# A change to a kernel

A Trainium2 kernel in raw Bass. Each change is traced through the code before it is run; then its result is given, and at the end why.

## The inputs

From the reference program:

~~~python
D_MODEL = 1024
BATCH = 1
SEQ = 1024
DEPTH = 1
CHUNK = 64
N_META = 16
N_PAD = CHUNK - N_META
WINDOW = 128
WINDOW_CHUNKS = WINDOW // CHUNK
HEAD_DIM = 64
N_Q_HEADS = 8
N_KV_HEADS = 2
Q_PER_KV = N_Q_HEADS // N_KV_HEADS
ATTN_WIDTH = N_Q_HEADS * HEAD_DIM
KV_WIDTH = N_KV_HEADS * HEAD_DIM
POOL_WIDTH = D_MODEL // 2
POOL_WINDOWS = (2, 4, 8, 16)
N_POOL_GROUPS = len(POOL_WINDOWS)
POOL_GROUP = POOL_WIDTH // N_POOL_GROUPS
MAX_POOL = max(POOL_WINDOWS)
N_BRANCHES = 2
IN_WIDTH = ATTN_WIDTH + 2 * KV_WIDTH + POOL_WIDTH + N_BRANCHES * D_MODEL
REL_BUCKETS = 32
REL_MAX_DIST = 128
N_GROUPS = 4
EXPERTS_PER_GROUP = 4
N_EXPERTS = N_GROUPS * EXPERTS_PER_GROUP
TOP_K_INNER = 2
D_EXPERT = 256
EPS = 1e-6
NEG_INF = -1e30
kernel_name = "hybrid_swa_sink_pool_hmoe_block"
_drawn_inputs = setup_inputs
def setup_inputs(seed: int = 0) -> dict:
    key = jax.random.key(seed)
    ks = jax.random.split(key, 21)
    nrm = lambda k, shape, s: jax.random.normal(k, shape, jnp.float32) * s
    return {
        "x": nrm(ks[0], (BATCH, SEQ, D_MODEL), 1.0),
        "meta_tokens": nrm(ks[1], (N_META, D_MODEL), 1.0),
        "rel_bias": nrm(ks[2], (REL_BUCKETS, N_Q_HEADS), 0.5),
        "attn_norm_g": 1.0 + nrm(ks[3], (DEPTH, D_MODEL), 0.05),
        "w_in": nrm(ks[4], (DEPTH, D_MODEL, IN_WIDTH), D_MODEL ** -0.5),
        "b_in": nrm(ks[5], (DEPTH, IN_WIDTH), 0.02),
        "sinks": nrm(ks[6], (DEPTH, N_Q_HEADS), 1.0),
        "pool_w": nrm(ks[7], (DEPTH, N_POOL_GROUPS, POOL_GROUP, POOL_GROUP), POOL_GROUP ** -0.5),
        "pool_scale": 1.0 + nrm(ks[8], (DEPTH, POOL_WIDTH), 0.1),
        "w_attn_out": nrm(ks[9], (DEPTH, ATTN_WIDTH, D_MODEL), ATTN_WIDTH ** -0.5),
        "w_pool_out": nrm(ks[10], (DEPTH, POOL_WIDTH, D_MODEL), POOL_WIDTH ** -0.5),
        "w_o": nrm(ks[11], (DEPTH, D_MODEL, D_MODEL), D_MODEL ** -0.5),
        "ffn_norm_g": 1.0 + nrm(ks[12], (DEPTH, D_MODEL), 0.05),
        "w_router_group": nrm(ks[13], (DEPTH, D_MODEL, N_GROUPS), D_MODEL ** -0.5),
        "b_router_group": nrm(ks[14], (DEPTH, N_GROUPS), 0.01),
        "w_router_expert": nrm(ks[15], (DEPTH, D_MODEL, N_EXPERTS), D_MODEL ** -0.5),
        "b_router_expert": nrm(ks[16], (DEPTH, N_GROUPS, EXPERTS_PER_GROUP), 0.01),
        "w_gate": nrm(ks[17], (DEPTH, N_EXPERTS, D_MODEL, D_EXPERT), D_MODEL ** -0.5),
        "w_up": nrm(ks[18], (DEPTH, N_EXPERTS, D_MODEL, D_EXPERT), D_MODEL ** -0.5),
        "w_down": nrm(ks[19], (DEPTH, N_EXPERTS, D_EXPERT, D_MODEL), D_EXPERT ** -0.5),
        "final_norm_g": 1.0 + nrm(ks[20], (D_MODEL,), 0.05),
    }
def setup_inputs(seed=0):
    import zlib
    import numpy as np
    out = dict(_drawn_inputs(seed))
    spreads = {}
    factors = {'b_in': 2.845, 'sinks': 8.0, 'b_router_group': 5.399, 'b_router_expert': 6.189}
    for name, (base, spread) in spreads.items():
        noise = np.random.default_rng([zlib.crc32(name.encode()), seed]).standard_normal(out[name].shape)
        drawn = base * np.exp(spread * noise) if base else spread * noise
        out[name] = jnp.asarray(drawn.astype(out[name].dtype))
    for name, factor in factors.items():
        out[name] = (out[name] * factor).astype(out[name].dtype)
    return out
~~~

## The kernel

This version passes the check below. Parts that the changes do not touch are left out, as marked.

~~~python
from contextlib import ExitStack
import numpy as np
import concourse.bass as bass
from concourse import mybir
from concourse.alu_op_type import AluOpType as ALU
ACT = mybir.ActivationFunctionType
AX = mybir.AxisListType
F32 = mybir.dt.float32
F32R = mybir.dt.float32r
I32 = mybir.dt.int32
ds = bass.ds
P = 128
D = 1024
KT = D // P
SEQ = 1024
TT = SEQ // P
HALF = 512
CHUNK = 64
NCH = SEQ // CHUNK
META = 16
PAD = CHUNK - META
STREAM = CHUNK + SEQ
UCOLS = META + SEQ
WIDE = (0, 352, 696, UCOLS)
NHEADS, NKV, HD = 8, 2, 64
NQT = NHEADS // NKV
KEYS = 2 * CHUNK + META
POOL_WINDOWS = (2, 4, 8, 16)
BUCKETS, MAX_DIST = 32, 128
REL0 = 3 * CHUNK + META - 1
RELS = 272
ZP, ZK, ZV, ZQ = 0, 4, 5, 6
NPROJ = 10
NGATE = 2 * KT
NBLK = NPROJ + NGATE + KT
NG, EPG = 4, 4
NE = NG * EPG
DE = 256
SLOT = 128
MAXT = 32
NPK = 2 * TT
NR = NG + NE
LAST_GROUPS = ((0, 1), (1, 3), (3, 5), (5, 7), (7, 8))
EPS = 1e-6
NEG = -1e30
C_ID, C_ROW, C_LT, C_ONE, C_U16 = 0, 128, 256, 384, 512
C_THR = 768
C_J = 802
C_TOK = 835
C_W4 = 843
C_DUMP = 847
NCONST = 848
G_A, G_B, G_PS, G_SINK, G_RB = 0, 8, 34, 38, 42
G_B2 = G_RB + NR
NPARAM = G_B2 + NGATE
def bc(ap, axis, n):
    ap = ap.unsqueeze(axis)
    shape = list(ap.shape)
    shape[axis] = n
    return ap.broadcast_to(shape)
def after(eng, sem, value):
    if isinstance(value, int) and value <= 0:
        return
    eng.wait_ge(sem, value)
def build(nc, A, out):
    ctx = ExitStack()
    with ctx:
        base = 16512
        ctx.enter_context(nc.sbuf_tensor("arena", [P, 53200], F32))
        def at(name, shape, dt, off):
            return nc.alloc_sbuf_tensor_at(name, shape, dt, offset=base + off)
        def sem(name):
            return ctx.enter_context(nc.semaphore(name))
        U0 = 0
        W0 = U0 + 2 * KT * UCOLS * 4
        O0 = W0 + 24576
        Z0 = O0 + 32768
        T0 = Z0 + NPROJ * STREAM * 4
        C0 = T0 + 26624
        u_hi = at("u_hi", [P, KT, UCOLS], F32R, U0)
        u_lo = at("u_lo", [P, KT, UCOLS], F32R, U0 + KT * UCOLS * 4)
        raw = at("raw", [P, 2, 1024], F32, W0)
        w_hi = at("w_hi", [P, 2, 1024], F32R, W0 + 8192)
        w_lo = at("w_lo", [P, 2, 1024], F32R, W0 + 16384)
        x_in = at("x_in", [P, TT, D], F32, O0)
        u_tok = at("u_tok", [P, 4, D], F32, Z0)
        meta_in = at("meta_in", [META, D], F32, Z0 + 16384)
        meta_u = at("meta_u", [META, D], F32, Z0 + 20480)
        junk = at("junk", [P, D], F32, Z0 + 24576)
        meta_g = at("meta_g", [P, KT, META], F32, Z0 + 28672)
        z = at("z", [P, NPROJ, STREAM], F32, Z0)
        bias = at("bias", [P, 3, NQT, KEYS], F32, T0)
        prob = at("prob", [P, 2, NQT, KEYS], F32, T0 + 6912)
        q_bd = at("q_bd", [P, 2, NQT, P], F32, T0 + 11520)
        v_sl = at("v_sl", [P, 2, P], F32, T0 + 15616)
        v_tok = at("v_tok", [P, 2, P], F32, T0 + 16640)
        v_meta = at("v_meta", [META, P], F32, T0 + 17664)
        p_t = at("p_t", [P, 2, NQT * P], F32, T0 + 18176)
        p_tm = at("p_tm", [META, 2, NQT * P], F32, T0 + 22272)
        softs = at("softs", [P, 2, 8, NQT], F32, T0 + 26368)
        rel_sb = at("rel_sb", [NHEADS, RELS], F32, T0 + 18176)
        rel_w = at("rel_w", [BUCKETS, NHEADS], F32, T0 + 19328)
        rel_oh = at("rel_oh", [BUCKETS, RELS], F32, T0 + 19392)
        pool_a = at("pool_a", [P, UCOLS], F32, O0)
        pool_b = at("pool_b", [P, UCOLS], F32, O0 + 4160)
        o_hi = at("o_hi", [P, NQT, SEQ], F32R, O0)
        o_lo = at("o_lo", [P, NQT, SEQ], F32R, O0 + 16384)
        y_lo = at("y_lo", [P, NQT, SEQ], F32R, Z0)
        y_hi = at("y_hi", [P, NQT, SEQ], F32R, Z0 + NQT * STREAM * 4)
        M0 = Z0 + NQT * STREAM * 4 + 16384
        wo_raw = at("wo_raw", [P, KT, D], F32, M0)
        assert M0 + 32768 <= C0
        mix_hi = at("mix_hi", [P, KT, SEQ], F32R, U0)
        mix_lo = at("mix_lo", [P, KT, SEQ], F32R, U0 + 32768)
        wo_hi = at("wo_hi", [P, KT, D], F32R, O0)
        wo_lo = at("wo_lo", [P, KT, D], F32R, Z0)
        h = at("h", [P, TT, D], F32, M0)
        u2 = at("u2", [P, 2, D], F32, W0 + 8192)
# ... lines 119 to 151 left out
        cst = at("cst", [P, NCONST], F32, C0)
        par = at("par", [P, NPARAM], F32, C0 + 18304)
        pool_w = at("pool_w", [P, NQT, P], F32, C0 + 3648)
        sig = at("sig", [P, 2, SEQ], F32, C0 + 5696)
        gffn = at("gffn", [P, D], F32, C0 + 13888)
        st = at("st", [P, 8, TT + 1], F32, C0 + 17984)
        negsink = at("negsink", [P, NQT], F32, C0 + 18272)
        gates = at("gates", [P, MAXT + 1], F32, C0 + 5696)
        idx = at("idx", [P, MAXT + 1], I32, C0 + 5696 + 160)
        dest = at("dest", [P, MAXT + 1], I32, C0 + 5696 + 768)
        texp_i = at("texp_i", [1, MAXT + 2], I32, C0 + 5696 + 384)
        idx_s = at("idx_s", [P, 2], I32, C0 + 5696 + 576)
        dest_s = at("dest_s", [P, 2], I32, C0 + 5696 + 608)
        spare = at("spare", [P, 4], F32, C0 + 5696 + 704)
        gatew = at("gatew", [P, NPK], F32, C0 + 5696 + 640)
        junk2 = at("junk2", [P, D], F32, C0 + 5696 + 1024)
        ident = cst[:, C_ID:C_ID + P]
        bank = [ctx.enter_context(nc.psum_tensor(f"bank{i}{i + 1}", [P, 2, HALF], F32)) for i in range(0, 8, 2)]
        def bk(i):
            return bank[i // 2][:, i % 2, :]
        rel_d = nc.dram_tensor("rel_scratch", (CHUNK, NHEADS, RELS), F32, kind="Internal")
        u2_d = nc.dram_tensor("u2_scratch", (SEQ, D), F32, kind="Internal")
        sig_d = nc.dram_tensor("sig_scratch", (NGATE, P, SEQ), F32, kind="Internal")
        y_d = nc.dram_tensor("y_scratch", (2 * SEQ + P, D), F32, kind="Internal")
        consts_in, rest_in, relw_in = sem("consts_in"), sem("rest_in"), sem("relw_in")
        x_loaded = [sem(f"x_loaded{i}") for i in range(TT)]
        meta_loaded = sem("meta_loaded")
        blk_loaded = [sem(f"blk_loaded{i}") for i in range(2)]
        blk_hi, blk_lo = sem("blk_hi"), sem("blk_lo")
        sumsq, ms_ready, rt_ready, rstd_ready = sem("sumsq"), sem("ms_ready"), sem("rt_ready"), sem("rstd_ready")
        chain = sem("chain")
        u_scaled, u_turned, u_hi_ready, u_lo_ready = sem("u_scaled"), sem("u_turned"), sem("u_hi_ready"), sem("u_lo_ready")
        proj_done, proj_read0, proj_read1 = sem("proj_done"), sem("proj_read0"), sem("proj_read1")
        zeroed = sem("zeroed")
        pooled = sem("pooled")
        rel_mm, rel_copied, rel_stored, bias_in, bias_masked = (
            sem("rel_mm"), sem("rel_copied"), sem("rel_stored"), sem("bias_in"), sem("bias_masked"))
        vm_turned, vm_ready = sem("vm_turned"), sem("vm_ready")
        q_ready, v_ready = sem("q_ready"), sem("v_ready")
        scored, v_turned, v_copied = sem("scored"), sem("v_turned"), sem("v_copied")
# ... lines 192 to 224 left out
        sig_in, wo_in, wo_hi_ready, wo_lo_ready = sem("sig_in"), sem("wo_in"), sem("wo_hi_ready"), sem("wo_lo_ready")
        tiles_known, dest_copied = sem("tiles_known"), sem("dest_copied")
        spare_done = sem("spare_done")
        blk = ctx.enter_context(nc.Block())
        def pairs(eng, n, body):
            body(0, 0)
            body(1, 1)
            with eng.Fori(1, n // 2) as r:
                for s in range(2):
                    body(r * 2 + s, s)
        @blk.sync
        def _(sp):
            sp.dma_start(cst[:], A["consts"]).then_inc(consts_in, 16)
            for i in range(4):
                sp.dma_start(x_in[:, i, :], A["x"][i]).then_inc(x_loaded[i], 16)
            sp.dma_start(par[:], A["params"]).then_inc(consts_in, 16)
            for i in range(4, TT):
                sp.dma_start(x_in[:, i, :], A["x"][i]).then_inc(x_loaded[i], 16)
            sp.dma_start(meta_in[:], A["meta"]).then_inc(meta_loaded, 16)
            def load_block(src, m, s):
                after(sp, blk_hi, m - 1)
                after(sp, blk_lo, m - 1)
                sp.dma_start(raw[:, s, :], src).then_inc(blk_loaded[s], 16)
            load_block(A["w_seq"][0], 0, 0)
            load_block(A["w_seq"][1], 1, 1)
            sp.dma_start(rel_w[:], A["rel_bias"]).then_inc(relw_in, 16)
            sp.dma_start(rel_oh[:], A["rel_onehot"]).then_inc(relw_in, 16)
            sp.dma_start(pool_w[:], A["pool_w"]).then_inc(rest_in, 16)
            sp.dma_start(gffn[:], A["g_ffn"].partition_broadcast(P)).then_inc(rest_in, 16)
            sp.wait_ge(rel_copied, 1)
            sp.dma_start(rel_d.ap().rearrange("q h n -> h q n"), bc(rel_sb[:], 1, CHUNK)).then_inc(rel_stored, 16)
# ... lines 256 to 265 left out
            def load_blocks(a, b):
                with sp.Fori(a // 2, b // 2) as r:
                    for s in range(2):
                        load_block(A["w_seq"][ds(r * 2 + s, 1)].rearrange("o p n -> p (o n)"), r * 2 + s, s)
            load_blocks(2, NPROJ + NGATE + 2)
            sp.wait_ge(att_lo, NCH)
            sp.dma_start(wo_raw[:], A["w_o"].rearrange("k p n -> p k n")).then_inc(wo_in, 16)
            sp.dma_start(w_r[:], A["w_router"]).then_inc(rest_in, 16)
            load_blocks(NPROJ + NGATE + 2, NBLK)
            for i in range(TT):
# ... lines 276 to 282 left out
            def load_expert(j, s):
                e = sp.value_load(texp_i[0:1, ds(j, 1)], min_val=0, max_val=NE - 1)
                after(sp, gu_done, j - 1)
                sp.dma_start(w_gu[:, s, :, :], A["w_gu"][ds(e, 1)].rearrange("o p (k n) -> p (o k) n", k=KT)).then_inc(gu_in[s], 16)
                after(sp, down_done, j - 1)
                sp.dma_start(w_d[:, s, :, :], A["w_d"][ds(e, 1)].rearrange("o p (k n) -> p (o k) n", k=2)).then_inc(d_in[s], 16)
# ... lines 289 to 292 left out
                    load_expert(r * 2 + s, s)
            sp.wait_ge(down_done, more * 2 + 2)
            sp.dma_start(gfin[:], A["g_fin"].partition_broadcast(P)).then_inc(gfin_in, 16)
            for s in range(2):
                sp.wait_ge(y_stored[s], more * 16 + 16)
            for i in range(TT):
                sp.dma_start(y_g[:, i, :, :], y_d.ap()[0:2 * SEQ, :].rearrange("(c i p) n -> i p c n", c=2, i=TT)[i]).then_inc(yg_in[i], 16)
            for i in range(TT):
                sp.wait_ge(out_ready, i + 1)
                sp.dma_start(out[i], o_sb[:, i % 4, :]).then_inc(out_stored[i % 4], 16)
            for s in range(4):
                sp.wait_ge(out_stored[s], 16 * TT // 4)
        @blk.tensor
        def _(pe):
            mm = nc.tensor.matmul
            pe.wait_ge(consts_in, 32)
            n = 0
            for hf in range(2):
                for i in range(4):
                    pe.wait_ge(u_scaled, 4 * hf + i + 1)
                for k in range(KT):
                    after(pe, u_hi_ready, n - 1)
                    after(pe, u_lo_ready, n - 1)
                    for i in range(4):
                        last = nc.tensor.transpose(bk(n % 2)[:, i * P:(i + 1) * P], u_tok[:, i, k * P:(k + 1) * P], ident)
                    last.then_inc(u_turned, 1)
                    n += 1
            pe.wait_ge(meta_scaled, 1)
            for k in range(KT):
                last = nc.tensor.transpose(bk(2)[:, k * META:(k + 1) * META], meta_u[:, k * P:(k + 1) * P],
                                           cst[0:META, C_ID:C_ID + META])
            last.then_inc(u_turned, 1)
            pe.wait_ge(relw_in, 32)
            mm(bk(3)[0:NHEADS, 0:RELS], rel_w[:], rel_oh[:], start=True, stop=True).then_inc(rel_mm, 1)
            def product(dst, s, k, wk, cols, first, last_):
                hi, lo = wk
                wh, wl = w_hi[:, s, k * P:(k + 1) * P], w_lo[:, s, k * P:(k + 1) * P]
                mm(dst, wh, hi[:, cols], start=first, stop=False)
                mm(dst, wh, lo[:, cols], start=False, stop=False)
                return mm(dst, wl, hi[:, cols], start=False, stop=last_)
            pe.wait_ge(u_hi_ready, 17)
            pe.wait_ge(u_lo_ready, 17)
            pe.wait_ge(rel_copied, 1)
            def project(n, s):
                pe.wait_ge(blk_hi, n + 1)
                pe.wait_ge(blk_lo, n + 1)
                after(pe, proj_read0, n - 1)
                after(pe, proj_read1, n - 1)
                for k in range(KT):
                    w = (u_hi[:, k, :], u_lo[:, k, :])
                    for c in range(3):
                        last = product(bk(3 * s + c)[:, 0:WIDE[c + 1] - WIDE[c]], s, k, w, slice(WIDE[c], WIDE[c + 1]),
                                       k == 0, k == KT - 1)
                last.then_inc(proj_done, 1)
# ... lines 347 to 349 left out
            pe.wait_ge(zeroed, 1)
            nc.tensor.transpose(bk(5)[0:META, 0:P], z[:, ZV, PAD:CHUNK], ident).then_inc(vm_turned, 1)
            pe.wait_ge(vm_ready, 1)
            def scores(f, s):
                pe.wait_ge(q_ready, f * 2 + 2)
                after(pe, biased, f)
                for t in range(NQT):
                    dst = bk(t // 2)[:, (t % 2) * KEYS:(t % 2 + 1) * KEYS]
                    mm(dst[:, 0:2 * CHUNK], q_bd[:, s, t, :], z[:, ZK, ds(f * CHUNK, 2 * CHUNK)], start=True, stop=True)
                    last = mm(dst[:, 2 * CHUNK:KEYS], q_bd[:, s, t, :], z[:, ZK, PAD:CHUNK], start=True, stop=True)
                last.then_inc(scored, 1)
                pe.wait_ge(v_ready, f + 1)
                after(pe, v_copied, f)
                nc.tensor.transpose(bk(5)[:, 0:P], v_sl[:, s, :], ident).then_inc(v_turned, 1)
            def turn_probs(f, s):
                pe.wait_ge(probs, f + 1)
                after(pe, pt_ready, f)
                after(pe, ptm_ready, f)
                for t in range(NQT):
                    nc.tensor.transpose(bk(2)[:, t * P:(t + 1) * P], prob[:, s, t, 0:2 * CHUNK], ident)
                    last = nc.tensor.transpose(bk(3)[0:META, t * P:(t + 1) * P], prob[:, s, t, 2 * CHUNK:KEYS], ident)
                last.then_inc(p_turned, 1)
            def attend(f, s):
                pe.wait_ge(pt_ready, f + 1)
                pe.wait_ge(ptm_ready, f + 1)
                pe.wait_ge(v_copied, f + 1)
                after(pe, att_hi, f)
                after(pe, att_lo, f)
                mm(bk(4), v_tok[:, s, :], p_t[:, s, :], start=True, stop=False)
                mm(bk(4), v_meta[:], p_tm[:, s, :], start=False, stop=True).then_inc(attended, 1)
            def gate_half(f, s, c):
                pe.wait_ge(blk_hi, f + (NPROJ + 1))
                pe.wait_ge(blk_lo, f + (NPROJ + 1))
                after(pe, sig_half_ready, f * 2 + (c - 1))
                cols = slice(META + c * HALF, META + (c + 1) * HALF)
                for k in range(KT):
                    last = product(bk(6 + c), s, k, (u_hi[:, k, :], u_lo[:, k, :]), cols, k == 0, k == KT - 1)
                last.then_inc(gz_half_done, 1)
            def att_step(f, s, next_=True):
                if next_:
                    scores(f + 1, 1 - s)
                gate_half(f, s, 0)
                turn_probs(f, s)
                gate_half(f, s, 1)
                attend(f, s)
# ... lines 395 to 402 left out
            pe.wait_ge(pooled, 1)
            pe.wait_ge(rest_in, 32)
            for gi in range(NQT):
                after(pe, y_hi_ready, gi - 1)
# ... lines 407 to 415 left out
            def branch(ft, q):
                pe.wait_ge(blk_hi, ft + (NPROJ + NGATE + 1))
                pe.wait_ge(blk_lo, ft + (NPROJ + NGATE + 1))
                after(pe, mix_hi_ready, ft - 1)
                after(pe, mix_lo_ready, ft - 1)
                for b, (hi, lo) in enumerate(((o_hi, o_lo), (y_hi, y_lo))):
                    for t in range(NQT):
                        for c in range(2):
                            last = product(bk(4 * q + 2 * b + c), q, b * NQT + t, (hi[:, t, :], lo[:, t, :]),
                                           slice(c * HALF, (c + 1) * HALF), t == 0, t == NQT - 1)
                last.then_inc(branches, 1)
            pe.wait_ge(sig_half_ready, 2 * NGATE)
            pairs(pe, KT, branch)
            pe.wait_ge(rest_in, 48)
            def out_proj(i):
                after(pe, h_ready, i - 1)
# ... lines 432 to 445 left out
            def turn_u2(i):
                pe.wait_ge(u2_ready, i + 1)
                after(pe, u2t_ready, i)
                for k in range(KT):
                    last = nc.tensor.transpose(bk(4 + k // 4)[:, (k % 4) * P:(k % 4 + 1) * P], u2[:, i % 2, k * P:(k + 1) * P], ident)
                last.then_inc(u2_turned, 1)
            def route(i):
                pe.wait_ge(u2t_ready, i + 1)
                for k in range(KT):
                    last = mm(bk(6)[:, i * NR:(i + 1) * NR], u2_t[:, i % 2, k, :], w_r[:, k, :], start=k == 0, stop=k == KT - 1)
                last.then_inc(routed, 1)
# ... lines 457 to 473 left out
            def turn_x(j, s, r):
                pe.wait_ge(xg_in[s], r * 16 + 16)
                after(pe, xt_a, j)
                after(pe, xt_b, j)
                for k in range(KT):
                    last = nc.tensor.transpose(bk(k // 4)[:, (k % 4) * P:(k % 4 + 1) * P], xg[:, s, k * P:(k + 1) * P], ident)
                last.then_inc(x_turned, 1)
            def gate_up(j, s, r):
                pe.wait_ge(xt_a, j + 1)
                pe.wait_ge(xt_b, j + 1)
                pe.wait_ge(gu_in[s], r * 16 + 16)
                after(pe, he_ready, j - 1)
                for k in range(KT):
                    last = mm(bk(2 + s), x_t[:, s, k, :], w_gu[:, s, k, :], start=k == 0, stop=k == KT - 1)
                last.then_inc(gu_done, 1)
            def turn_h(j, s):
                pe.wait_ge(he_ready, j + 1)
                after(pe, ht_ready, j)
                for k in range(2):
                    last = nc.tensor.transpose(bk(4)[:, k * P:(k + 1) * P], he[:, s, k * P:(k + 1) * P], ident)
                last.then_inc(he_turned, 1)
            def down(j, s, r):
                pe.wait_ge(ht_ready, j + 1)
                pe.wait_ge(d_in[s], r * 16 + 16)
                after(pe, y_a, j)
                after(pe, y_b, j)
                for c in range(2):
                    for k in range(2):
                        last = mm(bk(6 + c), h_t[:, s, k, :], w_d[:, s, k, c * HALF:(c + 1) * HALF], start=k == 0, stop=k == 1)
                last.then_inc(down_done, 1)
            def expert_pair(r):
                for s in range(2):
                    j = r * 2 + s
                    first = isinstance(r, int) and j == 0
                    gate_up(j, s, r)
                    if not first:
                        turn_h(j - 1, 1 - s)
                    turn_x(j + 1, 1 - s, r + s)
                    if not first:
                        down(j - 1, 1 - s, r - 1 + s)
# ... lines 514 to 521 left out
        def _(act):
            fn = nc.scalar.activation
            def round_block(s, loads):
                act.wait_ge(blk_loaded[s], loads * 16)
                fn(w_hi[:, s, :], raw[:, s, :], ACT.Copy).then_inc(blk_hi, 1)
            for i in range(4):
                act.wait_ge(x_loaded[i], 16)
                after(act, sumsq, i)
                fn(junk[:], x_in[:, i, :], ACT.Square, accum_out=st[:, 0, i:i + 1]).then_inc(sumsq, 1)
            act.wait_ge(ms_ready, 1)
            fn(st[:, 2, 0:4], st[:, 1, 0:4], ACT.Sqrt).then_inc(rt_ready, 1)
            for i in range(4, TT):
                act.wait_ge(x_loaded[i], 16)
                act.wait_ge(sumsq, i)
                fn(junk[:], x_in[:, i, :], ACT.Square, accum_out=st[:, 0, i:i + 1]).then_inc(sumsq, 1)
            act.wait_ge(meta_loaded, 16)
            act.wait_ge(sumsq, TT)
            fn(junk[0:META, :], meta_in[:], ACT.Square, accum_out=st[0:META, 0, TT:TT + 1]).then_inc(sumsq, 1)
            act.wait_ge(ms_ready, 2)
            fn(st[:, 2, 4:TT], st[:, 1, 4:TT], ACT.Sqrt)
            fn(st[0:META, 2, TT:TT + 1], st[0:META, 1, TT:TT + 1], ACT.Sqrt).then_inc(rt_ready, 1)
            round_block(0, 1)
            round_block(1, 1)
            act.wait_ge(consts_in, 32)
            n = 0
            for hf in range(2):
                for k in range(KT):
                    act.wait_ge(u_turned, n + 1)
                    fn(u_hi[:, k, META + hf * HALF:META + (hf + 1) * HALF], bk(n % 2), ACT.Copy, scale=par[:, G_A + k:G_A + k + 1]).then_inc(u_hi_ready, 1)
                    n += 1
            act.wait_ge(meta_ready, 1)
            fn(u_hi[:, :, 0:META], meta_g[:], ACT.Copy).then_inc(u_hi_ready, 1)
            act.wait_ge(rel_mm, 1)
            fn(rel_sb[:], bk(3)[0:NHEADS, 0:RELS], ACT.Copy).then_inc(rel_copied, 1)
            act.wait_ge(zeroed, 1)
            def read_proj(n, s, loads):
                act.wait_ge(proj_done, n + 1)
                b = par[:, ds(n + G_B, 1)]
                for c in range(2):
                    last = fn(z[:, ds(n, 1), PAD + WIDE[c]:PAD + WIDE[c + 1]].rearrange("p o n -> p (o n)"),
                              bk(3 * s + c)[:, 0:WIDE[c + 1] - WIDE[c]], ACT.Identity, bias=b)
                last.then_inc(proj_read0, 1)
                round_block(s, loads)
            read_proj(0, 0, 2)
# ... lines 566 to 569 left out
            act.wait_ge(vm_turned, 1)
            fn(v_meta[:], bk(5)[0:META, 0:P], ACT.Copy).then_inc(vm_ready, 1)
            def copy_v(f, s):
                act.wait_ge(v_turned, f + 1)
                after(act, attended, f - 1)
                fn(v_tok[:, s, :], bk(5)[:, 0:P], ACT.Copy).then_inc(v_copied, 1)
            def exponents(f, s):
                act.wait_ge(max_ready, f + 1)
                for t in range(NQT):
                    fn(prob[:, s, t, :], prob[:, s, t, :], ACT.Exp, bias=softs[:, s, 1, t:t + 1],
                       accum_out=softs[:, s, 3, t:t + 1])
                fn(softs[:, s, 4, :], softs[:, s, 2, :], ACT.Exp).then_inc(exps, 1)
            def keep_hi(f, s):
                act.wait_ge(attended, f + 1)
                o4 = bk(4).rearrange("p (t q) -> p t q", t=NQT)
                for g in range(NKV):
                    rows = slice(64 * g, 64 * g + 64)
                    last = fn(o_hi[rows, :, ds(f * CHUNK, CHUNK)], o4[rows, :, 64 * g:64 * g + 64], ACT.Copy)
                last.then_inc(att_hi, 1)
            def copy_pt(f, s):
                act.wait_ge(p_turned, f + 1)
                after(act, attended, f - 1)
                fn(p_t[:, s, :], bk(2), ACT.Copy).then_inc(pt_ready, 1)
            def sig_half(f, s, c, r):
                act.wait_ge(gz_half_done, f * 2 + (c + 1))
                if c == 0:
                    after(act, sig_stored[s], r * 16)
                fn(sig[:, s, c * HALF:(c + 1) * HALF], bk(6 + c), ACT.Sigmoid,
                   bias=par[:, ds(f + (G_B2 if c else G_B + NPROJ), 1)]).then_inc(sig_half_ready, 1)
            def att_step(f, s, r, next_=True, prev=True):
                if prev:
                    keep_hi(f - 1, 1 - s)
                if next_:
                    copy_v(f + 1, 1 - s)
                    exponents(f + 1, 1 - s)
                sig_half(f, s, 0, r)
                copy_pt(f, s)
                sig_half(f, s, 1, r)
                act.wait_ge(sig_half_ready, f * 2 + 2)
                act.dma_start(sig_d.ap()[ds(f, 1)].rearrange("o p n -> p (o n)"), sig[:, s, :]).then_inc(sig_stored[s], 16)
                round_block(s, r + (NPROJ // 2 + 2))
# ... lines 611 to 621 left out
            def load_sig(ft):
                act.dma_start(sig[:], sig_d.ap().rearrange("(b t) p n -> t p b n", b=2)[ds(ft, 1)].rearrange(
                    "o p b n -> p (o b) n")).then_inc(sig_in, 16)
# ... lines 625 to 627 left out
            for gi in range(NQT):
                act.wait_ge(y_done, gi + 1)
                fn(y_hi[:, gi, :].rearrange("p (c n) -> p c n", c=2), bank[gi % 2][:, :, :], ACT.Copy,
                   scale=par[:, G_PS + gi:G_PS + gi + 1]).then_inc(y_hi_ready, 1)
            def blend(ft, q, r):
                act.wait_ge(branches, ft + 1)
                if r is not None:
                    round_block(q, r + ((NPROJ + NGATE) // 2 + 2))
                act.wait_ge(mixed, ft + 1)
                if r is not None:
                    load_sig(ft + 1)
                fn(mix_hi[:, ds(ft, 1), :].rearrange("p o (c n) -> p (o c) n", c=2), bank[2 * q][:, :, :], ACT.Copy).then_inc(mix_hi_ready, 1)
            with act.Fori(0, KT // 2 - 1) as r:
                for q in range(2):
# ... lines 642 to 646 left out
            for k in range(KT):
                fn(wo_hi[:, k, :], wo_raw[:, k, :], ACT.Copy).then_inc(wo_hi_ready, 1)
                if k == 2:
                    blend(KT - 1, 1, None)
            def sumsq_h(i):
                act.wait_ge(h_ready, i + 1)
                act.wait_ge(sumsq, TT + 1 + i)
                fn(junk2[:], h[:, i, :], ACT.Square, accum_out=st[:, 0, i:i + 1]).then_inc(sumsq, 1)
                act.wait_ge(ms_ready, 3 + i)
                fn(st[:, 2, i:i + 1], st[:, 1, i:i + 1], ACT.Sqrt).then_inc(rt_ready, 1)
            def copy_u2t(i):
                act.wait_ge(u2_turned, i + 1)
                after(act, routed, i - 1)
                fn(u2_t[:, i % 2, :, :].rearrange("p (a k) n -> p a (k n)", a=2), bank[2][:, :, :], ACT.Copy).then_inc(u2t_ready, 1)
            for i in range(TT):
                sumsq_h(i)
# ... lines 663 to 673 left out
            def copy_xt(j, s):
                act.wait_ge(x_turned, j + 1)
                after(act, gu_done, j - 1)
                fn(x_t[:, s, 0:4, :].rearrange("p k n -> p (k n)"), bk(0), ACT.Copy).then_inc(xt_a, 1)
            def gate_sig(j, s):
                act.wait_ge(gu_done, j + 1)
                after(act, ha_ready, j - 1)
                fn(sg[:, s, :], bk(2 + s)[:, 0:DE], ACT.Sigmoid).then_inc(sg_ready, 1)
            def copy_ht(j, s):
                act.wait_ge(he_turned, j + 1)
                after(act, down_done, j - 1)
                fn(h_t[:, s, :, :].rearrange("p k n -> p (k n)"), bk(4)[:, 0:2 * P], ACT.Copy).then_inc(ht_ready, 1)
            def keep_y(j, s, r):
                act.wait_ge(down_done, j + 1)
                after(act, y_stored[s], r * 16)
                fn(y_sb[:, s, 0:HALF], bk(6), ACT.Copy).then_inc(y_a, 1)
            def expert_pair(r):
                for s in range(2):
                    j = r * 2 + s
                    first = isinstance(r, int) and j == 0
                    gate_sig(j, s)
                    if not first:
                        copy_ht(j - 1, 1 - s)
                    copy_xt(j + 1, 1 - s)
                    if not first:
                        keep_y(j - 1, 1 - s, r - 1 + s)
# ... lines 700 to 706 left out
            for n, (a, b) in enumerate(LAST_GROUPS):
                for i in range(a, b):
                    act.wait_ge(h_sum, i + 1)
                    after(act, last_ss, i)
                    fn(junk2[:], h[:, i, :], ACT.Square, accum_out=st[:, 0, i:i + 1]).then_inc(last_ss, 1)
                act.wait_ge(ms_ready, 3 + TT + n)
                fn(st[:, 2, a:b], st[:, 1, a:b], ACT.Sqrt).then_inc(rt_ready, 1)
        @blk.vector
        def _(dve):
            v = nc.vector
            steps = [0]
            def link(ins):
                steps[0] += 1
                ins.then_inc(chain, 1)
                dve.wait_ge(chain, steps[0])
            def mean_sq(c, rows=P):
                return v.tensor_scalar(st[0:rows, 1, c[0]:c[1]], st[0:rows, 0, c[0]:c[1]], 1.0 / D, EPS, ALU.mult, ALU.add)
            def inverse_root(c, rows=P):
                ms, rt, y, a, b = (st[0:rows, j, c[0]:c[1]] for j in range(1, 6))
                link(v.reciprocal(y, rt))
                link(v.tensor_tensor(a, y, y, ALU.mult))
                link(v.tensor_tensor(b, a, ms, ALU.mult))
                link(v.tensor_scalar(a, b, -0.5, 1.5, ALU.mult, ALU.add))
                link(v.tensor_tensor(y, y, a, ALU.mult))
            def keep_lo(m, s):
                dve.wait_ge(blk_hi, m + 1)
                v.tensor_tensor(w_lo[:, s, :], raw[:, s, :], w_hi[:, s, :].bitcast(F32), ALU.subtract).then_inc(blk_lo, 1)
            dve.wait_ge(sumsq, 4)
            mean_sq((0, 4)).then_inc(ms_ready, 1)
            dve.wait_ge(rt_ready, 1)
            inverse_root((0, 4))
            for i in range(4):
                v.tensor_scalar(u_tok[:, i, :], x_in[:, i, :], st[:, 3, i:i + 1], None, ALU.mult).then_inc(u_scaled, 1)
            dve.wait_ge(consts_in, 32)
            n = 0
            def u_lo_step(hf, k, n):
                dve.wait_ge(u_hi_ready, n + 1)
                cols = slice(META + hf * HALF, META + (hf + 1) * HALF)
                v.scalar_tensor_tensor(out=u_lo[:, k, cols], in0=bk(n % 2), scalar=par[:, G_A + k:G_A + k + 1],
                                       in1=u_hi[:, k, cols].bitcast(F32), op0=ALU.mult, op1=ALU.subtract).then_inc(u_lo_ready, 1)
            dve.wait_ge(sumsq, TT + 1)
            mean_sq((4, TT))
            mean_sq((TT, TT + 1), META).then_inc(ms_ready, 1)
            dve.wait_ge(rt_ready, 2)
            inverse_root((4, TT))
            inverse_root((TT, TT + 1), META)
            v.tensor_scalar(meta_u[:], meta_in[:], st[0:META, 3, TT:TT + 1], None, ALU.mult).then_inc(meta_scaled, 1)
            for k in range(KT):
                u_lo_step(0, k, k)
            dve.wait_ge(u_turned, KT)
            for i in range(4, TT):
                v.tensor_scalar(u_tok[:, i - 4, :], x_in[:, i, :], st[:, 3, i:i + 1], None, ALU.mult).then_inc(u_scaled, 1)
            for k in range(KT):
                u_lo_step(1, k, KT + k)
            dve.wait_ge(u_turned, 2 * KT + 1)
            v.tensor_tensor(meta_g[:], bk(2)[:, 0:KT * META].rearrange("p (k n) -> p k n", k=KT),
                            bc(par[:, G_A:G_A + KT], 2, META), ALU.mult).then_inc(meta_ready, 1)
            dve.wait_ge(u_hi_ready, 2 * KT + 1)
            v.tensor_tensor(u_lo[:, :, 0:META], meta_g[:], u_hi[:, :, 0:META].bitcast(F32), ALU.subtract).then_inc(u_lo_ready, 1)
            keep_lo(0, 0)
            keep_lo(1, 1)
            dve.wait_ge(u_lo_ready, 2 * KT + 1)
            v.memset(z[:, ZK:ZV + 1, 0:PAD], 0.0)
            v.memset(q_bd[:], 0.0)
            v.tensor_scalar(negsink[:], par[:, G_SINK:G_SINK + NQT], -1.0, None, ALU.mult).then_inc(zeroed, 1)
            def read_proj(n, s):
                dve.wait_ge(proj_done, n + 1)
                v.tensor_scalar(z[:, ds(n, 1), PAD + WIDE[2]:STREAM].rearrange("p o n -> p (o n)"),
                                bk(3 * s + 2)[:, 0:WIDE[3] - WIDE[2]],
                                par[:, ds(n + G_B, 1)], None, ALU.add).then_inc(proj_read1, 1)
                keep_lo(n + 2, s)
            pairs(dve, NPROJ, read_proj)
# ... lines 779 to 795 left out
            def normalise(f, s):
                dve.wait_ge(exps, f + 1)
                v.tensor_tensor(softs[:, s, 5, :], softs[:, s, 3, :], softs[:, s, 4, :], ALU.add).then_inc(sums, 1)
                dve.wait_ge(sums, f + 1)
                v.reciprocal(softs[:, s, 6, :], softs[:, s, 5, :]).then_inc(rsum, 1)
                dve.wait_ge(rsum, f + 1)
                for t in range(NQT):
                    last = v.tensor_scalar(prob[:, s, t, :], prob[:, s, t, :], softs[:, s, 6, t:t + 1], None, ALU.mult)
                last.then_inc(probs, 1)
            def keep_out_lo(f, s):
                dve.wait_ge(att_hi, f + 1)
                o4 = bk(4).rearrange("p (t q) -> p t q", t=NQT)
                for g in range(NKV):
                    rows = slice(64 * g, 64 * g + 64)
                    cols = ds(f * CHUNK, CHUNK)
                    last = v.tensor_tensor(o_lo[rows, :, cols], o4[rows, :, 64 * g:64 * g + 64],
                                           o_hi[rows, :, cols].bitcast(F32), ALU.subtract)
                last.then_inc(att_lo, 1)
            def copy_ptm(f, s):
                dve.wait_ge(p_turned, f + 1)
                after(dve, attended, f - 1)
                v.tensor_copy(p_tm[:, s, :], bk(3)[0:META, :]).then_inc(ptm_ready, 1)
            def att_step(f, s, ver=2, next_=True, prev=True):
                if prev:
                    keep_out_lo(f - 1, 1 - s)
                if next_:
                    add_bias(f + 1, 1 - s, ver)
                    normalise(f + 1, 1 - s)
                copy_ptm(f, s)
                keep_lo(f + (NPROJ + 2), s)
# ... lines 826 to 841 left out
            def blend(ft, q):
                dve.wait_ge(branches, ft + 1)
                dve.wait_ge(sig_in, ft * 16 + 16)
                sv = [sig[:, b, :].rearrange("p (c n) -> p c n", c=2) for b in range(2)]
                acc = bank[2 * q][:, :, :]
                v.tensor_tensor(acc, sv[0], acc, ALU.mult).then_inc(blended, 1)
                v.tensor_tensor(sv[1], sv[1], bank[2 * q + 1][:, :, :], ALU.mult).then_inc(blended, 1)
                dve.wait_ge(blended, ft * 2 + 2)
                v.tensor_tensor(acc, acc, sv[1], ALU.add).then_inc(mixed, 1)
            def keep_mix_lo(ft, q):
                dve.wait_ge(mix_hi_ready, ft + 1)
                v.tensor_tensor(mix_lo[:, ds(ft, 1), :].rearrange("p o (c n) -> p (o c) n", c=2), bank[2 * q][:, :, :],
                                mix_hi[:, ds(ft, 1), :].bitcast(F32).rearrange("p o (c n) -> p (o c) n", c=2),
                                ALU.subtract).then_inc(mix_lo_ready, 1)
# ... lines 856 to 863 left out
            for k in range(KT):
                dve.wait_ge(wo_hi_ready, k + 1)
                v.tensor_tensor(wo_lo[:, k, :], wo_raw[:, k, :], wo_hi[:, k, :].bitcast(F32), ALU.subtract).then_inc(wo_lo_ready, 1)
                if k == 2:
                    keep_mix_lo(KT - 1, 1)
            dve.wait_ge(rest_in, 48)
            for i in range(TT):
                m = NBLK + i
# ... lines 872 to 887 left out
            def first_of_max(x, mx, tmp, oh):
                link(v.tensor_reduce(mx, x, AX.X, ALU.max))
                link(v.tensor_tensor(tmp, x, bc(mx, 2, EPG), ALU.is_equal))
                link(v.tensor_tensor(tmp, tmp, w4, ALU.mult))
                link(v.tensor_reduce(r1[:, 15, :], tmp, AX.X, ALU.max))
                link(v.tensor_tensor(oh, tmp, bc(r1[:, 15, :], 2, EPG), ALU.is_equal))
# ... lines 894 to 938 left out
            link(v.tensor_reduce(texp[:, 0, 0:1], texp[:, 1, 0:MAXT // 2], AX.X, ALU.add))
            v.tensor_scalar(texp_i[0:1, MAXT:MAXT + 1], texp[0:1, 0, 0:1], -3.0, None, ALU.add).then_inc(tiles_known, 1)
            link(v.tensor_tensor(pos[:], bk(0)[:, 0:P].rearrange("p (i e) -> p i e", i=TT), off[:, 0:TT, :], ALU.add))
            link(v.scalar_tensor_tensor(out=pos[:], in0=bc(nt16[:, 1, :], 1, TT), scalar=float(SLOT), in1=pos[:],
# ... lines 943 to 970 left out
            def copy_xt(j, s):
                dve.wait_ge(x_turned, j + 1)
                after(dve, gu_done, j - 1)
                v.tensor_copy(x_t[:, s, 4:8, :].rearrange("p k n -> p (k n)"), bk(1)).then_inc(xt_b, 1)
            def hidden(j, s):
                dve.wait_ge(sg_ready, j + 1)
                v.scalar_tensor_tensor(out=ha[:, s, :], in0=bk(2 + s)[:, 0:DE], scalar=gates[:, ds(j, 1)],
                                       in1=sg[:, s, :], op0=ALU.mult, op1=ALU.mult).then_inc(ha_ready, 1)
                dve.wait_ge(ha_ready, j + 1)
                after(dve, he_turned, j - 1)
                v.tensor_tensor(he[:, s, :], ha[:, s, :], bk(2 + s)[:, DE:2 * DE], ALU.mult).then_inc(he_ready, 1)
            def keep_y(j, s, r):
                dve.wait_ge(down_done, j + 1)
                after(dve, y_stored[s], r * 16)
                v.tensor_copy(y_sb[:, s, HALF:D], bk(7)).then_inc(y_b, 1)
            def expert_pair(r):
                for s in range(2):
                    j = r * 2 + s
                    first = isinstance(r, int) and j == 0
                    hidden(j, s)
                    copy_xt(j + 1, 1 - s)
                    if not first:
                        keep_y(j - 1, 1 - s, r - 1 + s)
# ... lines 994 to 1000 left out
            def add_experts(a, b):
                for i in range(a, b):
                    dve.wait_ge(yg_in[i], 16)
                    v.tensor_tensor(h[:, i, :], h[:, i, :], y_g[:, i, 0, :], ALU.add).then_inc(h_half, 1)
                for i in range(a, b):
                    dve.wait_ge(h_half, i + 1)
                    v.tensor_tensor(h[:, i, :], h[:, i, :], y_g[:, i, 1, :], ALU.add).then_inc(h_sum, 1)
# ... lines 1008 to 1020 left out
        def _(pool):
            g = nc.gpsimd
            psteps = [0]
            def link(ins):
                psteps[0] += 1
                ins.then_inc(pool_chain, 1)
                pool.wait_ge(pool_chain, psteps[0])
# ... lines 1028 to 1044 left out
            def stage(f, s):
                after(pool, scored, f - 1)
                after(pool, v_ready, f)
                for gg in range(NKV):
                    rows = slice(64 * gg, 64 * gg + 64)
                    g.tensor_copy(q_bd[rows, s, :, 64 * gg:64 * gg + 64],
                                  z[rows, ZQ:ZQ + NQT, ds(f * CHUNK + CHUNK, CHUNK)]).then_inc(q_ready, 1)
                pool.wait_ge(q_ready, f * 2 + 2)
                after(pool, v_turned, f - 1)
                g.tensor_copy(v_sl[:, s, :], z[:, ZV, ds(f * CHUNK, 2 * CHUNK)]).then_inc(v_ready, 1)
# ... lines 1055 to 1059 left out
            def carry_waits():
                g.tensor_tensor(spare[:, 2:3], spare[:, 0:1], spare[:, 1:2], ALU.add).then_inc(spare_done, 1)
            def gather(j, s, r, carried):
                after(pool, xg_in[s], r * 16)
                after(pool, spare_done, carried)
                g.tensor_copy(idx_s[:, s:s + 1], idx[:, ds(j, 1)]).then_inc(idx_copied, 1)
                pool.wait_ge(idx_copied, j + 1)
                after(pool, x_turned, j - 1)
                carry_waits()
                g.indirect_dma_start(xg[:, s, :], None, u2_d.ap(),
                                     bass.IndirectOffsetOnAxis(ap=idx_s[:, s:s + 1], axis=0)).then_inc(xg_in[s], 16)
            def scatter(j, s, r, carried):
                after(pool, y_stored[s], r * 16)
                pool.wait_ge(spare_done, carried)
                g.tensor_copy(dest_s[:, s:s + 1], dest[:, ds(j, 1)]).then_inc(dest_copied, 1)
                pool.wait_ge(dest_copied, j + 1)
                pool.wait_ge(y_a, j + 1)
                pool.wait_ge(y_b, j + 1)
                after(pool, y_stored[1 - s], (r + s) * 16)
                carry_waits()
                g.indirect_dma_start(y_d.ap(), bass.IndirectOffsetOnAxis(ap=dest_s[:, s:s + 1], axis=0),
                                     y_sb[:, s, :], None).then_inc(y_stored[s], 16)
            gather(0, 0, 0, 0)
            gather(1, 1, 0, 1)
# ... lines 1084 to 1109 left out
def rel_onehot():
    rel = np.arange(RELS) - REL0
    n = np.abs(rel)
    half, exact = BUCKETS // 2, BUCKETS // 4
    steps = half - exact
    far = exact + sum((n * n >= exact * exact * 2 ** k).astype(int) for k in range(1, steps + 1))
    bucket = np.where(rel > 0, half, 0) + np.where(n < exact, n, np.minimum(far, half - 1))
    return (np.arange(BUCKETS)[:, None] == bucket[None]).astype(np.float32)
# ... lines 1118 to 1121 left out
    cols = np.concatenate([768 + np.arange(512), 512 + np.arange(256), heads, 1280 + np.arange(2048)])
    def blocks(w):
        k, n = w.shape[0] // P, w.shape[1] // P
        return w.reshape(k, P, n, P).transpose(2, 1, 0, 3).reshape(n, P, k * P)
    wb = blocks(w_in[:, cols])
    br = blocks(np.concatenate([f["w_attn_out"][0][heads], f["w_pool_out"][0]], axis=0))
    def col(v):
        return v.reshape(-1, P).T
# ... lines 1130 to 1149 left out
def kernel(**inputs):
    import concourse.bacc as bacc
    from concourse.bass_utils import run_bass_kernel_spmd
    nc = bacc.Bacc("TRN2", target_bir_lowering=False, num_devices=1)
    arrays = {k: np.ascontiguousarray(a) for k, a in layout(inputs).items()}
    aps = {k: nc.dram_tensor(k, a.shape, mybir.dt.from_np(a.dtype), kind="ExternalInput").ap() for k, a in arrays.items()}
    out = nc.dram_tensor("out", (TT, P, D), F32, kind="ExternalOutput").ap()
    build(nc, aps, out)
    r = run_bass_kernel_spmd(nc, [arrays], core_ids=[0])
    return r.results[0]["out"].reshape(1, SEQ, D)
~~~

## The check

Each version is built for the chip and then run in the instruction-level simulator with its race detector on. The run must end, and the outputs must be finite and agree with the reference within bounds. A version can fail by a data race, a semaphore race, a deadlock, NaN or inf, wrong values, a read of memory that it has not written, or a refusal by the build. The simulator fills memory that was never written with NaN and refuses most reads of bytes that still belong to an earlier tile.

## Change 1, to the kernel above

~~~diff
--- before.py
+++ after.py
@@ -41,6 +41,7 @@
 NPK = 2 * TT
 NR = NG + NE
 LAST_GROUPS = ((0, 1), (1, 3), (3, 5), (5, 7), (7, 8))
+WARM = 24
 EPS = 1e-6
 NEG = -1e30
 C_ID, C_ROW, C_LT, C_ONE, C_U16 = 0, 128, 256, 384, 512
@@ -83,11 +84,11 @@
         w_hi = at("w_hi", [P, 2, 1024], F32R, W0 + 8192)
         w_lo = at("w_lo", [P, 2, 1024], F32R, W0 + 16384)
         x_in = at("x_in", [P, TT, D], F32, O0)
-        u_tok = at("u_tok", [P, 4, D], F32, Z0)
-        meta_in = at("meta_in", [META, D], F32, Z0 + 16384)
-        meta_u = at("meta_u", [META, D], F32, Z0 + 20480)
-        junk = at("junk", [P, D], F32, Z0 + 24576)
-        meta_g = at("meta_g", [P, KT, META], F32, Z0 + 28672)
+        u_tok = at("u_tok", [P, TT, D], F32, Z0)
+        meta_in = at("meta_in", [META, D], F32, Z0 + 32768)
+        meta_u = at("meta_u", [META, D], F32, Z0 + 36864)
+        meta_g = at("meta_g", [P, KT, META], F32, Z0 + 40960)
+        junk = at("junk", [P, D], F32, T0)
         z = at("z", [P, NPROJ, STREAM], F32, Z0)
         bias = at("bias", [P, 3, NQT, KEYS], F32, T0)
         prob = at("prob", [P, 2, NQT, KEYS], F32, T0 + 6912)
@@ -173,7 +174,7 @@
         u2_d = nc.dram_tensor("u2_scratch", (SEQ, D), F32, kind="Internal")
         sig_d = nc.dram_tensor("sig_scratch", (NGATE, P, SEQ), F32, kind="Internal")
         y_d = nc.dram_tensor("y_scratch", (2 * SEQ + P, D), F32, kind="Internal")
-        consts_in, rest_in, relw_in = sem("consts_in"), sem("rest_in"), sem("relw_in")
+        consts_in, params_in, rest_in, relw_in = sem("consts_in"), sem("params_in"), sem("rest_in"), sem("relw_in")
         x_loaded = [sem(f"x_loaded{i}") for i in range(TT)]
         meta_loaded = sem("meta_loaded")
         blk_loaded = [sem(f"blk_loaded{i}") for i in range(2)]
@@ -237,7 +238,7 @@
             sp.dma_start(cst[:], A["consts"]).then_inc(consts_in, 16)
             for i in range(4):
                 sp.dma_start(x_in[:, i, :], A["x"][i]).then_inc(x_loaded[i], 16)
-            sp.dma_start(par[:], A["params"]).then_inc(consts_in, 16)
+            sp.dma_start(par[:], A["params"]).then_inc(params_in, 16)
             for i in range(4, TT):
                 sp.dma_start(x_in[:, i, :], A["x"][i]).then_inc(x_loaded[i], 16)
             sp.dma_start(meta_in[:], A["meta"]).then_inc(meta_loaded, 16)
@@ -305,16 +306,19 @@
         @blk.tensor
         def _(pe):
             mm = nc.tensor.matmul
-            pe.wait_ge(consts_in, 32)
+            pe.wait_ge(consts_in, 16)
+            for _ in range(WARM):
+                nc.tensor.transpose(bk(3)[:, 0:P], ident, ident)
             n = 0
             for hf in range(2):
                 for i in range(4):
                     pe.wait_ge(u_scaled, 4 * hf + i + 1)
                 for k in range(KT):
-                    after(pe, u_hi_ready, n - 1)
-                    after(pe, u_lo_ready, n - 1)
+                    after(pe, u_hi_ready, n - 3)
+                    after(pe, u_lo_ready, n - 3)
                     for i in range(4):
-                        last = nc.tensor.transpose(bk(n % 2)[:, i * P:(i + 1) * P], u_tok[:, i, k * P:(k + 1) * P], ident)
+                        last = nc.tensor.transpose(bk(4 + n % 4)[:, i * P:(i + 1) * P],
+                                                   u_tok[:, 4 * hf + i, k * P:(k + 1) * P], ident)
                     last.then_inc(u_turned, 1)
                     n += 1
             pe.wait_ge(meta_scaled, 1)
@@ -542,12 +546,13 @@
             fn(st[0:META, 2, TT:TT + 1], st[0:META, 1, TT:TT + 1], ACT.Sqrt).then_inc(rt_ready, 1)
             round_block(0, 1)
             round_block(1, 1)
-            act.wait_ge(consts_in, 32)
+            act.wait_ge(consts_in, 16)
+            act.wait_ge(params_in, 16)
             n = 0
             for hf in range(2):
                 for k in range(KT):
                     act.wait_ge(u_turned, n + 1)
-                    fn(u_hi[:, k, META + hf * HALF:META + (hf + 1) * HALF], bk(n % 2), ACT.Copy, scale=par[:, G_A + k:G_A + k + 1]).then_inc(u_hi_ready, 1)
+                    fn(u_hi[:, k, META + hf * HALF:META + (hf + 1) * HALF], bk(4 + n % 4), ACT.Copy, scale=par[:, G_A + k:G_A + k + 1]).then_inc(u_hi_ready, 1)
                     n += 1
             act.wait_ge(meta_ready, 1)
             fn(u_hi[:, :, 0:META], meta_g[:], ACT.Copy).then_inc(u_hi_ready, 1)
@@ -737,12 +742,13 @@
             inverse_root((0, 4))
             for i in range(4):
                 v.tensor_scalar(u_tok[:, i, :], x_in[:, i, :], st[:, 3, i:i + 1], None, ALU.mult).then_inc(u_scaled, 1)
-            dve.wait_ge(consts_in, 32)
+            dve.wait_ge(consts_in, 16)
+            dve.wait_ge(params_in, 16)
             n = 0
             def u_lo_step(hf, k, n):
                 dve.wait_ge(u_hi_ready, n + 1)
                 cols = slice(META + hf * HALF, META + (hf + 1) * HALF)
-                v.scalar_tensor_tensor(out=u_lo[:, k, cols], in0=bk(n % 2), scalar=par[:, G_A + k:G_A + k + 1],
+                v.scalar_tensor_tensor(out=u_lo[:, k, cols], in0=bk(4 + n % 4), scalar=par[:, G_A + k:G_A + k + 1],
                                        in1=u_hi[:, k, cols].bitcast(F32), op0=ALU.mult, op1=ALU.subtract).then_inc(u_lo_ready, 1)
             dve.wait_ge(sumsq, TT + 1)
             mean_sq((4, TT))
@@ -751,11 +757,12 @@
             inverse_root((4, TT))
             inverse_root((TT, TT + 1), META)
             v.tensor_scalar(meta_u[:], meta_in[:], st[0:META, 3, TT:TT + 1], None, ALU.mult).then_inc(meta_scaled, 1)
-            for k in range(KT):
+            for k in range(KT // 2):
                 u_lo_step(0, k, k)
-            dve.wait_ge(u_turned, KT)
             for i in range(4, TT):
-                v.tensor_scalar(u_tok[:, i - 4, :], x_in[:, i, :], st[:, 3, i:i + 1], None, ALU.mult).then_inc(u_scaled, 1)
+                v.tensor_scalar(u_tok[:, i, :], x_in[:, i, :], st[:, 3, i:i + 1], None, ALU.mult).then_inc(u_scaled, 1)
+            for k in range(KT // 2, KT):
+                u_lo_step(0, k, k)
             for k in range(KT):
                 u_lo_step(1, k, KT + k)
             dve.wait_ge(u_turned, 2 * KT + 1)
~~~

### Trace

1. The hunks, in order.
- `WARM = 24`: a new Python constant.
- Arena: `u_tok` grows from 4 to TT=8 slabs at Z0. `meta_in`, `meta_u` and `meta_g` move up to Z0+32768, +36864 and +40960, and `junk` moves to T0.
- Semaphores: `params_in` is new.
- Sync: the load of `par` increments `params_in` instead of `consts_in`.
- PE: it waits for `consts_in` 16, issues 24 transposes of `ident` into bank 3, and rotates the u transposes over banks 4 to 7 with lag n-3, reading slab `4 * hf + i`.
- ACT: it waits for both load semaphores, and its u copies read `bk(4 + n % 4)`.
- DVE: the same pair of waits and the same banks. The wait `dve.wait_ge(u_turned, KT)` is removed, slabs 4 to 7 are written in place, and the u_lo steps for k=4..7 come after that scaling.

2. Does the new layout fit and stay disjoint? `u_tok` takes 8*1024*4 = 32768 bytes, so Z0..+32768. `meta_in` ends at 36864, `meta_u` at 40960, and `meta_g` (8*16*4 = 512) at 41472. The z area is 10*1088*4 = 43520, so T0 starts above all four. `x_in` is at O0 and does not overlap. `junk` takes T0..T0+4096, inside the span of `bias` (3*4*144*4 = 6912). The early tenants `rel_sb`, `rel_w` and `rel_oh` start at T0+18176. The early names are pairwise disjoint.

3. Can `bias` be loaded while ACT still writes `junk`? The last write is the meta Square, which raises `sumsq` to 9. DVE waits for `sumsq` TT+1 before raising `ms_ready` to 2, and ACT does `act.wait_ge(ms_ready, 2)` long before `rel_copied`. Sync does `sp.wait_ge(rel_copied, 1)` before storing rel. The load of bias itself is in left-out lines, but a load that reads rel_scratch back belongs behind that store. The successive Squares into `junk` are spaced by `after(act, sumsq, i)` and `act.wait_ge(sumsq, i)`. `memset(q_bd)` starts at T0+11520, clear of `junk`.

4. When is the larger Z0 span overwritten by z? First comes `v.memset(z[:, ZK:ZV + 1, 0:PAD], 0.0)`, at byte 4*4352 = 17408, now inside `u_tok`. Before it DVE waits for `u_turned` 2*KT+1 = 17, which PE reaches only after all 16 groups and the meta transposes, so the PE reads of `u_tok` and `meta_u` have completed. `meta_g` (in z block 9) is read by ACT before `u_hi_ready` 17, for which DVE waits, and by DVE before `u_lo_ready` 17, for which DVE waits too. ACT writes z only after `act.wait_ge(zeroed, 1)`. DVE's own z writes follow the same point. No z write precedes the last old read.

5. Split semaphores: does each reader of `cst` and `par` still wait? `consts_in` now has one DMA and a total of 16. PE needs only `cst` in the printed lines, and waits for 16. ACT and DVE wait for `consts_in` 16 and `params_in` 16 before the first `G_A` scale. Later reads (`G_B`, `G_SINK`, `G_PS`) follow on those same engines. Each semaphore has one DMA, so a full 16 means all data landed, as the Trainium skill's DMA page says. Would any remaining wait for `consts_in` 32 hang? The printed ones are on PE, ACT and DVE, and all three are changed. The Pool lines 1028 to 1044 are left out, so a wait there cannot be excluded; nothing printed shows one.

6. The warm-up transposes: `nc.tensor.transpose(bk(3)[:, 0:P], ident, ident)`. Operands are fp32 SBUF 128x128 and the output is 512 bytes of one bank, which is legal. `ident` is `cst`, loaded by the awaited DMA. All 24 overwrite the same columns from one engine; the Trainium skill's TensorE page has matmuls start and complete in program order, so the writes are ordered. Who touches bank 3 next? `mm(bk(3)[0:NHEADS, 0:RELS], ..., start=True, stop=True)` on PE, after many intervening waits; its start clears the bits and overwrites rows 0:8, columns 0:272. ACT reads exactly that region after `rel_mm`. No other engine's read of bank 3 is printed before that point, so the warm data never reaches a result.

7. Ring of four banks: is a bank overwritten before both readers finish? Group n uses bank 4+n%4, whose earlier group is n-4, so `u_hi_ready` and `u_lo_ready` must be at least n-3.
- n=0..3: values -3..0, skipped; banks 4 to 7 are fresh.
- n=4: both at 1, so group 0 has been read by ACT and DVE.
- n=9: both at 6, group 5, bank 5.
- n=15: both at 12, group 11, bank 7.

ACT reads group n after `u_turned` n+1, and DVE reads it after `u_hi_ready` n+1, so they are not on one group's bank together. Could ACT reading group m+4 meet DVE reading group m in the same bank? Group m+4 is turned only after `u_lo_ready` m+1, which DVE raises after reading m. The bank conflict is closed.

8. Is there a cycle with the new DVE order?
- DVE scales slabs 0..3 (`u_scaled` 4), then waits for `sumsq` 9, `rt_ready` 2 and both loads. ACT reaches `rt_ready` 2 without needing PE.
- ACT's `round_block` 0 and 1 need only `blk_loaded` 16 each; sync's waits for m=0 and 1 are m-1 <= 0, skipped.
- PE turns n=0..3 freely; ACT makes `u_hi_ready` 4; DVE's k=0..3 make `u_lo_ready` 4.
- PE n=4..7 need `u_lo_ready` 1..4, all available. DVE meanwhile scales 4..7 (`u_scaled` 8) without needing PE.
- DVE k=4..7 need `u_hi_ready` 5..8, which follow from n=4..7. `u_lo_ready` becomes 8.
- PE n=8 needs `u_scaled` 5..8 and `u_lo_ready` 5; n=11 needs 8; n=15 needs 12, from DVE's second-half step k=3.
- Then `meta_scaled` 1 is already up, `u_turned` reaches 17, and `meta_ready` follows.

The chain ends.

9. What did the removed `u_turned` KT wait protect? It kept slabs 0..3 from being rewritten while PE read them. Slabs 4..7 are now separate bytes (Z0+16384..+32768). Their sources `x_in[:, i, :]` are behind `sumsq` 9, itself behind every `x_loaded`. The scales `st[:, 3, i]` end in `link(...)`, which waits on `chain`. Are the indices consistent? PE reads slab `4 * hf + i`, i=0..3: for hf=1 slabs 4..7, feeding columns META+512 onward, matching tokens 512 to 1023. The values are unchanged.

10. Handover of banks 4 to 7. `project(1)` uses banks 3, 4 and 5. PE waits for `u_hi_ready` 17, `u_lo_ready` 17 and `rel_copied` 1 first. The final users of banks 4 and 5 are n=12 and 13, both counted. `project(0)` uses 0 to 2; bank 2's meta read by DVE precedes `u_lo_ready` 17. Banks 6 and 7 (n=14, 15) next appear in `gate_half`, after the projections. All handovers are covered.

11. Weighing: no step ends in a fault. The riskiest new access is the reuse of bank 4 at n=4, closed by `after(pe, u_lo_ready, n - 3)`; next comes `junk` over the future `bias`, closed by `sp.wait_ge(rel_copied, 1)` for what is printed. The residue is a possible unseen consumer of `consts_in` 32 on Pool, which would hang. The forecast is a pass.

Verdict before the run: it passes the check (chance of passing: 90 in 100).

### Result

The version passed the check.

## Why change 1 passed

A near version failed with a semaphore race:

~~~text
SemaphoreRace: PE (I-414) waits for semaphore $100 consts_in >= 16, which can be met by SP (I-137) (incremented it to 16) and also by SP (I-142) (incremented it to 32): on hardware the wait may pass after either.
~~~

From that version to this one:

~~~diff
--- before.py
+++ after.py
@@ -175,5 +175,5 @@
         sig_d = nc.dram_tensor("sig_scratch", (NGATE, P, SEQ), F32, kind="Internal")
         y_d = nc.dram_tensor("y_scratch", (2 * SEQ + P, D), F32, kind="Internal")
-        consts_in, rest_in, relw_in = sem("consts_in"), sem("rest_in"), sem("relw_in")
+        consts_in, params_in, rest_in, relw_in = sem("consts_in"), sem("params_in"), sem("rest_in"), sem("relw_in")
         x_loaded = [sem(f"x_loaded{i}") for i in range(TT)]
         meta_loaded = sem("meta_loaded")
@@ -239,5 +239,5 @@
             for i in range(4):
                 sp.dma_start(x_in[:, i, :], A["x"][i]).then_inc(x_loaded[i], 16)
-            sp.dma_start(par[:], A["params"]).then_inc(consts_in, 16)
+            sp.dma_start(par[:], A["params"]).then_inc(params_in, 16)
             for i in range(4, TT):
                 sp.dma_start(x_in[:, i, :], A["x"][i]).then_inc(x_loaded[i], 16)
@@ -547,5 +547,6 @@
             round_block(0, 1)
             round_block(1, 1)
-            act.wait_ge(consts_in, 32)
+            act.wait_ge(consts_in, 16)
+            act.wait_ge(params_in, 16)
             n = 0
             for hf in range(2):
@@ -742,5 +743,6 @@
             for i in range(4):
                 v.tensor_scalar(u_tok[:, i, :], x_in[:, i, :], st[:, 3, i:i + 1], None, ALU.mult).then_inc(u_scaled, 1)
-            dve.wait_ge(consts_in, 32)
+            dve.wait_ge(consts_in, 16)
+            dve.wait_ge(params_in, 16)
             n = 0
             def u_lo_step(hf, k, n):
~~~

The easiest place to break is PE's early start. `pe.wait_ge(consts_in, 16)` lets the 24 warm-up transposes read `ident` as soon as the constants land. That wait is sound only if every increment of `consts_in` beyond the `cst` load's is ordered after the wait or after the `cst` load's increments. The line that keeps it so is `sp.dma_start(par[:], A["params"]).then_inc(params_in, 16)`.

In the near version that load still incremented `consts_in`. The message names PE's wait for 16 as met by SP I-137 (to 16) and by SP I-142 (to 32). Likely these are the `cst` and `par` loads: four x loads stand between them in the queue.

The rule comes from the message and agrees with the Trainium skill's DMA page: a DMA's increments arrive in parts from up to 16 engines, and two DMAs in flight on one semaphore can together fill a count before the first has fully landed. So 16 could have passed with `cst` incomplete.

With the total of `consts_in` now 16, a leftover wait for 32 would never end. ACT and DVE therefore wait for `consts_in` 16 and `params_in` 16, which still cover `par` before its first `G_A` read.

The bank ring holds too: with lag `n - 3`, group 4 needs both counters at 1, so group 0's readers are done.

The trace in hindsight. The forecast was right. Step 5 decided it: each load semaphore has one DMA, so a full 16 means the data landed. Step 11 ranked the reuse of bank 4 as riskiest, while the near run broke on the semaphore that step 5 had closed. The recounts hold: lag values 1, 6 and 12 at n=4, 9 and 15; `u_turned` 17; `sumsq` 9; 41472 bytes under the 43520 of z.

Two doubts rested on left-out lines: the load of `bias` over `junk` in step 3, and a possible Pool wait for `consts_in` 32 in step 5. The pass settles both for the simulator. A chip was not run.

To carry over. When a wait on a semaphore shared by two DMA loads is lowered to the first load's count, check that the second load moves to its own semaphore, or that its increment is ordered after the wait or after the first load's increments, and, if it moves, that every wait for the old total is rewritten.
